# A change to a kernel

A Trainium2 kernel in raw Bass. Each change is traced through the code before it is run; then its result is given, and at the end why.

## The inputs

From the reference program:

~~~python
D_MODEL = 1024
BATCH = 1
SEQ = 512
DEPTH = 1
CONV_CH = D_MODEL
CONV_WIDTH = 31
HEAD_DIM = 64
N_Q_HEADS = D_MODEL // HEAD_DIM
N_KV_HEADS = N_Q_HEADS // 8
GROUP = N_Q_HEADS // N_KV_HEADS
WINDOW = 128
ROT_DIM = HEAD_DIM // 4
ROPE_THETA = 500000.0
W_CONV_COLS = 2 * CONV_CH
W_Q_COLS = N_Q_HEADS * HEAD_DIM
W_KV_COLS = N_KV_HEADS * HEAD_DIM
W_GATE_COLS = 2 * D_MODEL
IN_COLS = W_CONV_COLS + W_Q_COLS + 2 * W_KV_COLS + W_GATE_COLS
N_EXPERTS = 32
TOP_K = 4
D_EXPERT = D_MODEL
SWIGLU_LIMIT = 7.0
SWIGLU_ALPHA = 1.702
EXPERT_BLOCK = 128
RMS_EPS = 1e-5
LN_EPS = 1e-5
kernel_name = "hybrid_conformer_swa_sink_moe_block"
F32 = jnp.float32
_drawn_inputs = setup_inputs
def setup_inputs(seed: int = 0) -> dict:
    key = jax.random.key(seed)
    ks = jax.random.split(key, 20)
    L, D, C, E, F = DEPTH, D_MODEL, CONV_CH, N_EXPERTS, D_EXPERT
    nrm = lambda k, shape, fan: jax.random.normal(k, shape, F32) * (fan ** -0.5)
    x = jax.random.normal(ks[0], (BATCH, SEQ, D), F32)
    positions = jnp.broadcast_to(jnp.arange(SEQ, dtype=jnp.int32), (BATCH, SEQ))
    return {
        "x": x,
        "positions": positions,
        "g_mix_norm": 1.0 + 0.02 * jax.random.normal(ks[1], (L, D), F32),
        "w_in": nrm(ks[2], (L, D, IN_COLS), D),
        "w_dw": nrm(ks[3], (L, CONV_WIDTH, C), CONV_WIDTH),
        "b_dw": 0.01 * jax.random.normal(ks[4], (L, C), F32),
        "g_conv_ln": 1.0 + 0.02 * jax.random.normal(ks[5], (L, C), F32),
        "b_conv_ln": 0.01 * jax.random.normal(ks[6], (L, C), F32),
        "w_conv_out": nrm(ks[7], (L, C, D), C),
        "attn_sinks": 0.5 * jax.random.normal(ks[8], (L, N_Q_HEADS), F32),
        "w_attn_out": nrm(ks[9], (L, N_Q_HEADS * HEAD_DIM, D), N_Q_HEADS * HEAD_DIM),
        "w_out": nrm(ks[10], (L, D, D), D),
        "g_ffn_norm": 1.0 + 0.02 * jax.random.normal(ks[11], (L, D), F32),
        "w_router": nrm(ks[12], (L, D, E), D),
        "b_router": 0.01 * jax.random.normal(ks[13], (L, E), F32),
        "w_mlp1": nrm(ks[14], (L, E, D, 2 * F), D),
        "b_mlp1": 0.01 * jax.random.normal(ks[15], (L, E, 2 * F), F32),
        "w_mlp2": nrm(ks[16], (L, E, F, D), F),
        "b_mlp2": 0.01 * jax.random.normal(ks[17], (L, E, D), F32),
        "g_final": 1.0 + 0.02 * jax.random.normal(ks[18], (D,), F32),
    }
def setup_inputs(seed=0):
    import zlib
    import numpy as np
    out = dict(_drawn_inputs(seed))
    spreads = {}
    factors = {'b_conv_ln': 2.803, 'attn_sinks': 5.901, 'b_mlp1': 8.0, 'b_mlp2': 8.0, 'g_final': 2.906}
    for name, (base, spread) in spreads.items():
        noise = np.random.default_rng([zlib.crc32(name.encode()), seed]).standard_normal(out[name].shape)
        drawn = base * np.exp(spread * noise) if base else spread * noise
        out[name] = __import__('jax').numpy.asarray(drawn.astype(out[name].dtype))
    for name, factor in factors.items():
        out[name] = (out[name] * factor).astype(out[name].dtype)
    return out
~~~

## The kernel

This version passes the check below. Parts that the changes do not touch are left out, as marked.

~~~python
from contextlib import ExitStack
import numpy as np
import concourse.bass as bass
from concourse import mybir
F32 = mybir.dt.float32
F32R = mybir.dt.float32r
BF16 = mybir.dt.bfloat16
I32 = mybir.dt.int32
ALU = mybir.AluOpType
ACT = mybir.ActivationFunctionType
AX = mybir.AxisListType
P = 128
D = 1024
SEQ = 512
# ... lines 15 to 20 stand in the diff
KV = 2
HD = 64
WIN = 128
SCALE = HD ** -0.5
EPS = 1e-5
E = 32
TOPK = 4
CAP = 96
G = 32
NG = CAP // G
K_EACH = 4
PAIRS = KB // 2
FC = 256
LIMIT = 7.0
ALPHA = 1.702
# ... lines 36 to 51 stand in the diff
K_P = K_HALFPI + 1
K_E = K_P + 1
K_TILE = K_E + E
K_SEG = K_TILE + TT
K_W = K_SEG + P
B_TRI, B_ONE, B_SLOT = 0, 128, 256
HOT = NG * P + CAP
B_TOK = B_SLOT + HOT
B_W = B_TOK + TT * 3
V_DW, V_BDW, V_GLN, V_BLN, V_GMIX, V_BR = 0, 248, 256, 264, 272, 280
V_W = 281
TWO_PI = 2.0 * np.pi
PI_A = 6.28125
PI_B = float(np.floor((TWO_PI - PI_A) * 2**20) / 2**20)
# ... lines 66 to 72 stand in the diff
SKIPPED = 4096.0
class Tensors:
    pass
class Chain:
    def __init__(self, eng, sem):
        self.eng, self.sem, self.n = eng, sem, 0
    def add(self, ins):
        ins.then_inc(self.sem, 1)
        self.n += 1
    def sync(self, back=0, base=0):
        self.eng.wait_ge(self.sem, base + self.n - back)
    def link(self, ins, base=0):
        self.add(ins)
        self.sync(0, base)
def at(ap3, i):
    return ap3[:, bass.ds(i, 1), :].rearrange("p a n -> p (a n)")
# ... lines 89 to 92 left out
def rotated(t, j):
    return t.kT[:, j, WIN:] if j < KV else t.qT[:, j - KV, :]
def bias_part(x):
    return x % TT, x // TT, (0, 1, 2, 3, 6, 7, 0, 1)[x]
def gated_bias(pe, t, x):
    j, c, b = bias_part(x)
    pe.matmul(t.bank[b][:, :], t.gT[:, j, :], t.b2[:, c * SEQ:(c + 1) * SEQ], start=True, stop=True).then_inc(t.s_bias, 1)
# ... lines 100 to 102 left out
def dense_half(nc, t):
    bank = t.bank
    ident = t.kf[:, K_ID:K_ID + P]
    eps = t.eps[:, 0:1]
    with nc.Block() as block:
        @block.sync
        def _(sp):
# ... lines 110 to 115 left out
            with sp.Fori(1, C_KV // NSLOT) as r:
                for s in range(NSLOT):
                    sp.wait_ge(t.s_prod, (r - 1) * NSLOT + s + 1)
                    sp.dma_start(t.wring[:, s, :], t.d_dense[bass.ds(r * NSLOT + s, 1)].rearrange("a p n -> (a p) n")).then_inc(t.s_w[s], 16)
            for n in range(C_KV, C_GATE + NSLOT):
                if n != SKIP:
                    if n - NSLOT != SKIP:
                        sp.wait_ge(t.s_prod, used(n - NSLOT))
                    sp.dma_start(t.wring[:, n % NSLOT, :], t.d_dense[n]).then_inc(t.s_w[n % NSLOT], 16)
            with sp.Fori(C_GATE // NSLOT + 1, N_CHUNK // NSLOT) as r:
                for s in range(NSLOT):
                    sp.wait_ge(t.s_prod, (r - 1) * NSLOT + s)
                    sp.dma_start(t.wring[:, s, :], t.d_dense[bass.ds(r * NSLOT + s, 1)].rearrange("a p n -> (a p) n")).then_inc(t.s_w[s], 16)
            sp.wait_ge(t.s_prod, used(C_WOUT - 1))
# ... lines 130 to 135 left out
            sp.wait_ge(t.s_prod, used(N_CHUNK - 1))
# ... lines 137 to 141 left out
        @block.gpsimd
        def _(pool):
            pool.memset(t.cT[:, :, 0:HALO], 0.0).then_inc(t.s_zero, 1)
            pool.memset(t.kT[:, :, 0:WIN], 0.0).then_inc(t.s_zero, 1)
            pool.memset(t.v[:, 0, :], 0.0).then_inc(t.s_zero, 1)
            def weight_rest(slot, hi, count):
                pool.wait_ge(t.s_whi, count)
                pool.tensor_tensor(t.wlo[:, slot, :], t.wring[:, slot, :], hi.bitcast(F32), ALU.subtract).then_inc(t.s_wlo, 1)
            def rest(x, hi, lo, k, count):
                pool.wait_ge(t.s_hi, count)
                pool.tensor_tensor(lo[:, k, :], x[:, k, :], hi[:, k, :].bitcast(F32), ALU.subtract).then_inc(t.s_lo, 1)
            def add_rows(which, rows, k):
                if k > 1:
                    pool.wait_ge(t.s_csum, which * (KB - 1) + k - 1)
                total = t.csum[:, which, :]
                pool.tensor_tensor(total, rows[:, 0, :] if k == 1 else total, rows[:, k, :], ALU.add).then_inc(t.s_csum, 1)
            def add_conv(k):
                pool.wait_ge(t.s_conv, k + 1)
                add_rows(0, t.cv, k)
            for n in range(2):
# ... lines 162 to 177 stand in the diff
                i = n - C_GATE - I_MEAN - 1
                for j in range(2 * i, 2 * i + 2) if 0 <= i < 5 else ():
                    x = rotated(t, j)
                    if j == 0:
                        pool.wait_ge(t.s_evac, C_KV + KV)
                    if j >= 2:
# ... lines 184 to 191 stand in the diff
                weight_rest(n % NSLOT, upper(t, n), used(n))
                rest(t.mix, t.mix_hi, t.mix_lo, k, 2 * KB + k + 1)
            for n in range(C_WOUT + 2, N_CHUNK):
                weight_rest(n % NSLOT, upper(t, n), used(n))
        @block.scalar
        def _(act):
            act.dma_start(t.kb32[:, :], t.d_kb).then_inc(t.s_const, 16)
            act.dma_start(t.chan[:, :], t.d_chan).then_inc(t.s_const, 16)
# ... lines 200 to 202 left out
            def weight_upper(slot, hi, loaded):
                act.wait_ge(t.s_w[slot], loaded)
                act.activation(hi, t.wring[:, slot, :], ACT.Copy).then_inc(t.s_whi, 1)
            act.wait_ge(t.s_eps, 1)
            act.activation(t.nv1[:, 0:1], t.eps[:, 0:1], ACT.Sqrt).then_inc(t.s_root, 1)
# ... lines 208 to 210 left out
            for n in range(2):
                weight_upper(n, upper(t, n), 16)
            act.wait_ge(t.s_stat, 1)
            act.activation(t.rstd[:, :], bank[7][:, :], ACT.Sqrt, bias=eps).then_inc(t.s_root, 1)
            for k in range(KB):
                act.wait_ge(t.s_uT, k + 1)
                act.activation(t.u_hi[:, k, :], t.uT[:, k, :], ACT.Copy).then_inc(t.s_hi, 1)
# ... lines 218 to 252 stand in the diff
                for k in range(4 * (i - I_MEAN), 4 * (i - I_MEAN) + 4) if i in (I_MEAN, I_MEAN + 1) else ():
                    act.wait_ge(t.s_cent, k + 1)
                    act.activation(t.xT[:, k, :], t.cv[:, k, :], ACT.Square).then_inc(t.s_lnsq, 1)
                for k in range(4 * (i - I_VAR), 4 * (i - I_VAR) + 4) if i in (I_VAR, I_VAR + 1) else ():
                    act.wait_ge(t.s_lnt, k + 1)
                    act.activation(t.xT[:, k, :], t.cv[:, k, :], ACT.Sigmoid, bias=t.chan[:, V_BLN + k:V_BLN + k + 1],
                                   scale=t.chan[:, V_GLN + k:V_GLN + k + 1]).then_inc(t.s_lns, 1)
# ... lines 260 to 278 stand in the diff
                    act.wait_ge(t.s_pv, u)
                act.activation(t.pT[:, 0, :, :], halves(bank[4][:, :], P), ACT.Copy).then_inc(t.s_ept0, 1)
                act.wait_ge(t.s_pv, u + 1)
                act.activation(heads_of(t.o_hi, u), halves(bank[6][:, 0:2 * WIN], WIN), ACT.Copy).then_inc(t.s_eo, 1)
                if u + 2 < NU:
                    exponentials(u + 2)
                if u == 0:
                    weight_upper((C_COUT + 1) % NSLOT, upper(t, C_COUT + 1), 16 * loads(C_COUT + 1))
                elif u % 2 and u > 1:
                    n = C_COUT + (u + 1) // 2
                    act.wait_ge(t.s_prod, used(n - 2))
                    weight_upper(n % NSLOT, upper(t, n), 16 * loads(n))
            n = C_AOUT + 1
            act.wait_ge(t.s_prod, used(n - 2))
            weight_upper(n % NSLOT, upper(t, n), 16 * loads(n))
# ... lines 294 to 297 left out
            for n in range(C_AOUT + 2, N_CHUNK):
                act.wait_ge(t.s_prod, used(n - 2))
                weight_upper(n % NSLOT, upper(t, n), 16 * loads(n))
                k = n - C_AOUT - 2
                if k < KB:
                    act.wait_ge(t.s_merge, KB + k + 1)
                    act.activation(t.mix_hi[:, k, :], t.mix[:, k, :], ACT.Copy).then_inc(t.s_hi, 1)
            act.activation(t.nv1[:, 0:1], t.eps[:, 0:1], ACT.Sqrt).then_inc(t.s_root, 1)
            for j in range(TT):
# ... lines 307 to 309 left out
                act.activation(t.u2[:, j, :], t.h[:, j, :], ACT.Square, accum_out=t.ss[:, j:j + 1]).then_inc(t.s_ss, 1)
                act.wait_ge(t.s_ss, j + 1)
                act.activation(t.ss[:, j:j + 1], t.ss[:, j:j + 1], ACT.Sqrt, bias=eps, scale=1.0 / D).then_inc(t.s_root, 1)
            for j in range(TT):
                act.wait_ge(t.s_ut, 2 * j + 1)
                act.activation(t.u2T[:, 0:4, j * P:(j + 1) * P], halves(bank[2 * (j % 2)][:, :], P), ACT.Copy).then_inc(t.s_eut0, 1)
            act.wait_ge(t.s_top, 1)
            for j in range(TT):
                act.activation(t.gexp[:, j, :], t.logits[:, j, :], ACT.Exp, bias=t.nv1[:, j:j + 1]).then_inc(t.s_gexp, 1)
        @block.tensor
        def _(pe):
            def parts(out, lhs_hi, lhs_lo, rhs_hi, rhs_lo, start, stop):
                for i, (a, b) in enumerate(((lhs_hi, rhs_hi), (lhs_lo, rhs_hi), (lhs_hi, rhs_lo))):
                    mm = pe.matmul(out, a, b, start=start and i == 0, stop=stop and i == 2)
                return mm
            def product(out, s, hi, count, rhs_hi, rhs_lo, ks=range(KB), ready=False):
                pe.wait_ge(t.s_wlo, count)
                for k in ks:
                    if ready:
                        pe.wait_ge(t.s_lo, k + 1)
                    mm = parts(out, hi[:, k * P:(k + 1) * P], t.wlo[:, s, k * P:(k + 1) * P], rhs_hi[:, k, :], rhs_lo[:, k, :], k == 0, k == KB - 1)
                if KB - 1 in ks:
                    mm.then_inc(t.s_prod, 1)
# ... lines 333 to 339 stand in the diff
                    pe.wait_ge(t.s_masked, 2 * (u - 1))
                for x in range(2):
                    for half in range(2):
                        rows = slice(half * HD, half * HD + HD)
                        mm = pe.matmul(bank[2 * (u % 2) + half][:, x * 2 * WIN:(x + 1) * 2 * WIN], t.qT[rows, hp + x, blk * WIN:(blk + 1) * WIN],
                                       t.kT[rows, kv, blk * WIN:(blk + 2) * WIN], start=True, stop=True)
                mm.then_inc(t.s_score, 1)
# ... lines 347 to 351 left out
            for s in range(NSLOT):
                product(bank[s][:, :], s, upper(t, s), s + 1, t.u_hi, t.u_lo, ready=(s == 0))
            with pe.Fori(1, C_KV // NSLOT) as r:
                for s in range(NSLOT):
                    pe.wait_ge(t.s_evac, r * 4 + s - 3)
                    product(bank[s][:, :], s, upper(t, s), r * 4 + s + 1, t.u_hi, t.u_lo)
            for n in range(C_KV, SKIP):
                pe.wait_ge(t.s_evac, n - 3)
                product(bank[n % NSLOT][:, :], n % NSLOT, upper(t, n), used(n), t.u_hi, t.u_lo)
            for n in range(C_GATE, C_COUT):
                s, i = n % NSLOT, n - C_GATE
                if i == I_MEAN:
                    pe.wait_ge(t.s_csum, KB - 1)
                    pe.matmul(bank[6][:, :], t.kf[:, K_MEAN:K_MEAN + P], t.csum[:, 0, :], start=True, stop=True).then_inc(t.s_stat, 1)
                if i == I_VAR:
# ... lines 367 to 375 stand in the diff
                        mm = pe.transpose(bank[4][:, j * P:(j + 1) * P], t.vT[:, j * P:(j + 1) * P], ident)
                    mm.then_inc(t.s_vt, 1)
                if i >= I_MEAN:
                    for j in range(2 * (i - I_MEAN), min(2 * (i - I_MEAN) + 2, KB + KV)):
                        if j >= 2:
                            pe.wait_ge(t.s_rot, j - 1)
                        else:
                            pe.wait_ge(t.s_v, 1)
                        pe.matmul(bank[4 + j % 2][:, :], t.kf[:, K_ROT:K_ROT + P], rotated(t, j), start=True, stop=True).then_inc(t.s_swap, 1)
            def turn_probs(u):
                pe.wait_ge(t.s_prob, u + 1)
                for kt in (1, 0):
                    if u:
                        pe.wait_ge((t.s_ept0, t.s_ept1)[kt], u)
                    for x in range(4):
                        mm = pe.transpose(bank[4 + kt][:, x * P:(x + 1) * P], t.sm[:, u % 2, x, kt * P:(kt + 1) * P], ident)
                    mm.then_inc(t.s_pt, 1)
            def values(u):
                blk, kv = (u // 2) % 4, u // 8
                pe.wait_ge(t.s_ept0, u + 1)
# ... lines 396 to 401 stand in the diff
                                       t.pT[:, kt, 2 * half:2 * half + 2, :], start=(kt == 0), stop=(kt == 1))
                mm.then_inc(t.s_pv, 1)
            def half_product(x):
                n = C_COUT + x // 2
                if x < 2:
                    pe.wait_ge(t.s_lo, KB + 4 * x + 4)
# ... lines 408 to 414 stand in the diff
                turn_probs(u)
                if u:
                    half_product(u - 1)
                values(u)
            half_product(NU - 1)
            pe.wait_ge(t.s_masked, 2 * NU)
            pe.wait_ge(t.s_olo, NU)
            for n in range(C_AOUT, C_WOUT):
                if n >= C_AOUT + NSLOT:
                    pe.wait_ge(t.s_merge, KB + n - C_AOUT - NSLOT + 1)
                product(bank[n % NSLOT][:, :], n % NSLOT, upper(t, n), used(n), t.o_hi, t.o_lo)
            pe.wait_ge(t.s_merge, 2 * KB)
            for k in range(KB):
                n = C_WOUT + k
                pe.wait_ge(t.s_wlo, used(n))
                pe.wait_ge(t.s_lo, 2 * KB + k + 1)
                for j in range(TT):
                    for c in range(2):
                        tok, col = slice(j * P, (j + 1) * P), slice(c * SEQ, (c + 1) * SEQ)
                        mm = parts(bank[2 * j + c][:, :], t.mix_hi[:, k, tok], t.mix_lo[:, k, tok], upper(t, n)[:, col], t.wlo[:, n % NSLOT, col],
# ... lines 435 to 437 left out
                mm.then_inc(t.s_prod, 1)
# ... lines 439 to 481 left out
        @block.vector
        def _(dve):
# ... lines 484 to 490 left out
            dve.wait_ge(t.s_root, 2)
            step.link(dve.reciprocal(t.rstd[:, :], t.rstd[:, :]))
            for k in range(KB):
                dve.scalar_tensor_tensor(t.uT[:, k, :], t.xT[:, k, :], t.chan[:, V_GMIX + k:V_GMIX + k + 1], t.rstd[:, :],
# ... lines 495 to 499 left out
            step.link(dve.tensor_scalar(t.cos[:, :], t.cos[:, :], ROUND, None, ALU.subtract))
            for part in (PI_A, PI_B, PI_C):
                step.link(dve.scalar_tensor_tensor(t.ang[:, :], t.cos[:, :], -part, t.ang[:, :], ALU.mult, ALU.add))
            step.link(dve.tensor_scalar(t.ang[:, :], t.ang[:, :], 3.1415925, -3.1415925, ALU.min, ALU.max))
            dve.tensor_scalar(t.cos[:, :], t.ang[:, :], -1.0, None, ALU.mult).then_inc(t.s_ang, 1)
            dve.wait_ge(t.s_ang, 1)
            dve.tensor_tensor(t.cos[:, :], t.cos[:, :], t.ang[:, :], ALU.max).then_inc(t.s_ang, 1)
# ... lines 507 to 513 stand in the diff
                def weight(k):
                    return t.chan[:, bass.ds(i * TAPS + V_DW + k, 1)]
                dve.wait_ge(t.s_evac, i * 2 + 2)
# ... lines 517 to 529 stand in the diff
            for k in range(KB):
                dve.tensor_tensor(t.cv[:, k, :], t.cv[:, k, :], bank[6][:, :], ALU.subtract).then_inc(t.s_cent, 1)
            dve.wait_ge(t.s_rope, 2)
            dve.wait_ge(t.s_evac, C_KV + KV)
            for i in range(KB + KV):
                x = rotated(t, i)
                dve.wait_ge(t.s_swap, i + 1)
                step.link(dve.tensor_tensor(t.odd[:, :], bank[4 + i % 2][:, :], t.sin[:, :], ALU.mult))
                dve.wait_ge(t.s_xcos, i + 1)
                dve.tensor_tensor(x, t.xcos[:, i % 2, :], t.odd[:, :], ALU.add).then_inc(t.s_rot, 1)
                dve.wait_ge(t.s_rot, i + 1)
                if i == 2 * (I_VAR - I_MEAN) - 1:
                    dve.wait_ge(t.s_cent, KB)
                    dve.wait_ge(t.s_root, 3)
                    step.link(dve.reciprocal(t.rstd[:, :], t.rstd[:, :]))
                    for k in range(KB):
                        dve.tensor_tensor(t.cv[:, k, :], t.cv[:, k, :], t.rstd[:, :], ALU.mult).then_inc(t.s_lnt, 1)
            def masked(u):
                blk = (u // 2) % 4
# ... lines 549 to 555 stand in the diff
                    dve.tensor_tensor(t.sm[:, u % 2, 2 * half:2 * half + 2, :], halves(bank[2 * (u % 2) + half][:, :], 2 * WIN), mask,
                                      ALU.add).then_inc(t.s_masked, 1)
                dve.wait_ge(t.s_masked, 2 * (u + 1))
                mx, sinks = t.mx[:, u, :], t.sinks[:, 4 * (u // 8 * 2 + u % 2):4 * (u // 8 * 2 + u % 2) + 4]
                step.link(dve.tensor_reduce(mx, t.sm[:, u % 2, :, :], AX.X, ALU.max))
                step.link(dve.scalar_tensor_tensor(mx, mx, SCALE, sinks, ALU.mult, ALU.max))
                step.link(dve.tensor_scalar(t.negm[:, u, :], mx, -1.0, None, ALU.mult))
                dve.tensor_tensor(t.esink[:, u, :], sinks, t.negm[:, u, :], ALU.add).then_inc(t.s_max, 1)
# ... lines 564 to 566 left out
            def gate_conv(k):
                dve.wait_ge(t.s_prod, used(C_COUT + k))
                dve.tensor_tensor(t.mix[:, k, :], bank[7][:, :], t.gates[:, k, :], ALU.mult).then_inc(t.s_merge, 1)
            def probabilities(u):
                dve.wait_ge(t.s_exp, 5 * (u + 1))
                step.link(dve.tensor_tensor(t.rsum[:, u, :], t.rsum[:, u, :], t.esink[:, u, :], ALU.add))
                step.link(dve.reciprocal(t.rsum[:, u, :], t.rsum[:, u, :]))
                for x in range(4):
                    step.add(dve.tensor_scalar(t.sm[:, u % 2, x, :], t.sm[:, u % 2, x, :], t.rsum[:, u, x:x + 1], None, ALU.mult))
                step.sync()
                dve.sem_inc(t.s_prob, 1)
# ... lines 578 to 588 stand in the diff
                dve.wait_ge(t.s_pt, 2 * u + 1)
                if u:
                    dve.wait_ge(t.s_pv, u)
                dve.tensor_copy(t.pT[:, 1, :, :], halves(bank[5][:, :], P)).then_inc(t.s_ept1, 1)
                if u + 2 < NU:
                    masked(u + 2)
                if u + 1 < NU:
                    probabilities(u + 1)
# ... lines 597 to 601 left out
            for k in range(KB):
                dve.wait_ge(t.s_prod, used(C_AOUT + k))
                step.link(dve.tensor_tensor(t.odd[:, :], bank[(C_AOUT + k) % NSLOT][:, :], t.gates[:, KB + k, :], ALU.mult))
                dve.tensor_tensor(t.mix[:, k, :], t.mix[:, k, :], t.odd[:, :], ALU.add).then_inc(t.s_merge, 1)
                dve.wait_ge(t.s_merge, KB + k + 1)
            dve.wait_ge(t.s_x, 16)
            def residual(j):
                if j < TT - 1:
                    dve.wait_ge(t.s_rows, j + 1)
                else:
                    dve.wait_ge(t.s_prod, used(N_CHUNK - 1))
                for c in range(2):
                    dve.tensor_tensor(t.h[:, j, c * SEQ:(c + 1) * SEQ], t.h[:, j, c * SEQ:(c + 1) * SEQ], bank[2 * j + c][:, :], ALU.add).then_inc(t.s_h, 1)
            def normed(j):
                dve.wait_ge(t.s_root, 5 + j)
# ... lines 617 to 630 left out
            dve.tensor_scalar(t.lT[:, :], bank[4][:, 0:P], t.chan[:, V_BR:V_BR + 1], None, ALU.add).then_inc(t.s_lt, 1)
# ... lines 632 to 670 left out
            for m in range(2, -(-SEQ // CAP)):
# ... lines 672 to 710 left out
            dve.tensor_copy(t.first[:, :], bank[4][:, 0:P]).then_inc(t.s_efirst, 1)
def mixture(nc, t):
    bank = t.bank
    ident = t.kf[:, K_ID:K_ID + P]
    PT, PX, PY = (5, 0, 1), (3, 4), (6, 7)
    with nc.Block() as block:
        def expert_of(eng, i):
            return eng.value_load(t.lists[0:1, bass.ds(i, 1)], min_val=0, max_val=E - 1)
        def piece_count(eng):
            return eng.value_load(t.lists[0:1, P:P + 1], min_val=E, max_val=E + MORE)
        @block.sync
        def _(sp):
# ... lines 723 to 725 left out
            with sp.Fori(1, n) as i:
                e = expert_of(sp, i)
                for q in range(PAIRS):
                    sp.wait_ge(t.s_w1used, i * PAIRS + (q + 1 - PAIRS))
                    sp.dma_start(t.w1[:, 2 * q:2 * q + 2, :], t.d_w1[bass.ds(e, 1), q].rearrange("e p a n -> (e p) a n")).then_inc(t.s_w1[q], 16)
                for q in range(2):
                    sp.wait_ge(t.s_w2used, i * 2 + (q - 1))
                    sp.dma_start(t.w2[:, 2 * q:2 * q + 2, :, :],
                                 t.d_w2[bass.ds(e, 1), q].rearrange("e p j a n -> (e p) j a n")).then_inc(t.s_w2[q], 16)
# ... lines 735 to 739 left out
        @block.gpsimd
        def _(pool):
            n = piece_count(pool)
            def gather():
                pool.indirect_dma_start(out=t.xg[:, :], out_offset=None, in_=t.d_u2, in_offset=bass.IndirectOffsetOnAxis(ap=t.gidx[:, 0:1], axis=0),
                                        bounds_check=SEQ - 1, oob_is_err=False).then_inc(t.s_gather, 16)
# ... lines 746 to 749 left out
            with pool.Fori(0, n) as i:
# ... lines 751 to 757 left out
                pool.indirect_dma_start(out=t.d_y, out_offset=bass.IndirectOffsetOnAxis(ap=t.sidx[:, 0:1], axis=0), in_=t.ysb[:, :],
# ... lines 759 to 761 left out
        @block.scalar
        def _(act):
            n = piece_count(act)
            def turn(i):
                act.wait_ge(t.s_xt, i * 2 + 1)
                act.activation(t.xe[:, 0:4, :], halves(bank[PX[0]][:, 0:4 * CAP], CAP), ACT.Copy).then_inc(t.s_xe, 1)
            turn(0)
            with act.Fori(0, n) as i:
                act.wait_ge(t.s_spread, i + 1)
                act.wait_ge(t.s_hfree, i * NG + NG)
                for half in range(2):
                    act.activation(t.b1[:, half * FC:(half + 1) * FC], bank[PY[half]][:, FC:], ACT.Copy).then_inc(t.s_b1, 1)
                for g in range(NG):
                    act.wait_ge(t.s_glu, i * NG + g + 1)
                    act.activation(t.sig[:, g, :], t.hb[:, g, 0:FC], ACT.Sigmoid, scale=ALPHA).then_inc(t.s_sig, 1)
# ... lines 777 to 779 left out
                for g in range(NG):
# ... lines 781 to 784 left out
                    for c in range(4):
                        token = slice(c * G, (c + 1) * G)
                        out = act.activation(t.ysb[g * G:(g + 1) * G, c * FC:(c + 1) * FC], bank[PY[g % 2]][token, 0:FC], ACT.Copy,
                                             scale=t.sgate[token, bass.ds(i * NG + g, 1)])
                    out.then_inc(t.s_ysb, 1)
        @block.tensor
        def _(pe):
            n = piece_count(pe)
            def dispatch(i):
                e = expert_of(pe, i)
                pe.wait_ge(t.s_hot, i + 1)
                for g in range(NG):
                    for j in range(TT):
                        pe.matmul(bank[5][:, 4 * g:4 * g + 3], t.hot[:, j, g * P:(g + 1) * P], t.bring[:, j, bass.ds(e, 1), 3:6].rearrange("p a n -> p (a n)"),
                                  start=(j == 0), stop=(j == TT - 1))
                for j in range(TT):
                    mm = pe.matmul(bank[5][0:CAP, 32:39], t.hot[:, j, NG * P:], t.bring[:, j, bass.ds(e, 1), 0:7].rearrange("p a n -> p (a n)"),
# ... lines 802 to 893 left out
            with pe.Fori(0, n) as i:
# ... lines 895 to 897 left out
                tokens = pe.value_load(t.lists[0:1, bass.ds(i + 2 * P, 1)], min_val=0, max_val=SEQ)
# ... lines 899 to 902 left out
        @block.vector
        def _(dve):
# ... lines 905 to 908 left out
            def find(i, chain, base):
                e = expert_of(dve, i)
                for j in range(TT):
                    ins = dve.tensor_scalar(t.hot[:, j, :], t.kb[:, B_SLOT:B_SLOT + HOT], t.first[:, bass.ds(i, 1)],
                                            t.place[:, j, bass.ds(e, 1)], ALU.add, ALU.is_equal)
                    if j < TT - 1:
                        chain.add(ins)
                chain.sync(0, base)
                ins.then_inc(t.s_hot, 1)
            def slots(i, chain, base):
# ... lines 919 to 921 left out
                chain.sync(0, base)
                dve.wait_ge(t.s_slots, i + 2)
                row, spare = t.rowf[:, 7:8], t.rowf[:, 8:9]
                chain.add(dve.tensor_tensor(row, t.rowf[:, 0:1], t.rowf[:, 1:2], ALU.add))
                chain.link(dve.tensor_scalar(spare, t.rowf[:, 2:3], -SKIPPED, SKIPPED, ALU.mult, ALU.add), base)
                dve.scalar_tensor_tensor(t.gidx[:, :], row, 0.25, spare, ALU.mult, ALU.add).then_inc(t.s_gidx, 1)
                chain.add(dve.tensor_tensor(spare, spare, t.rowf[:, 6:7], ALU.add))
                chain.link(dve.tensor_tensor(t.slot[:, :, 0], t.slot[:, :, 0], t.slot[:, :, 1], ALU.add), base)
                chain.add(dve.tensor_tensor(t.srow[:, bass.ds(i, 1)], row, spare, ALU.add))
                chain.link(dve.tensor_tensor(t.sgate[:, bass.ds(i * NG, NG)], t.slot[:, :, 0], t.slot[:, :, 2], ALU.add), base)
            def pick(i):
                e = expert_of(dve, i)
                dve.tensor_copy(halves(t.pick[:, :], G), t.kf[:, bass.ds(e * 4 + K_ID, 4)].unsqueeze(2).to_broadcast([P, 4, G])).then_inc(t.s_pick, 1)
# ... lines 935 to 937 left out
            def gated(i, g, chain, base):
# ... lines 939 to 947 left out
                chain.link(dve.tensor_scalar(t.hb[:, g, FC:], t.hb[:, g, FC:], LIMIT, -LIMIT, ALU.min, ALU.max), base)
                dve.wait_ge(t.s_glu, i * NG + g + 1)
                chain.link(dve.scalar_tensor_tensor(t.a[:, g, :], t.hb[:, g, FC:], 1.0, t.hb[:, g, 0:FC], ALU.add, ALU.mult), base)
# ... lines 951 to 961 left out
            for x in range(2 * TT):
                j, c, b = bias_part(x)
                half = t.h[:, j, c * SEQ:(c + 1) * SEQ]
# ... lines 965 to 967 left out
            STEPS = 3 + 7 + 2 * NG
            with dve.Fori(0, n) as i:
                step, base = Chain(dve, t.s_step), i * STEPS
                find(i + 1, step, base)
                slots(i + 1, step, base)
# ... lines 973 to 976 left out
                dve.tensor_copy(t.sidx[:, :], t.srow[:, bass.ds(i, 1)]).then_inc(t.s_sidx, 1)
                for g in range(NG):
                    gated(i, g, step, base)
# ... lines 980 to 983 left out
                assert step.n == STEPS, step.n
# ... lines 985 to 991 left out
def finish(nc, t):
    with nc.Block() as block:
        @block.sync
# ... lines 995 to 1001 left out
        @block.scalar
        def _(act):
            act.activation(t.nv1[:, 0:1], t.eps[:, 0:1], ACT.Sqrt).then_inc(t.s_froot, 1)
            for j in range(TT):
                act.wait_ge(t.s_sum, (TOPK - 1) * TT + j + 1)
                act.activation(t.u2[:, j, :], t.h[:, j, :], ACT.Square, accum_out=t.ss[:, j:j + 1]).then_inc(t.s_fss, 1)
                act.wait_ge(t.s_fss, j + 1)
                act.activation(t.ss[:, j:j + 1], t.ss[:, j:j + 1], ACT.Sqrt, bias=t.eps[:, 0:1], scale=1.0 / D).then_inc(t.s_froot, 1)
        @block.vector
# ... lines 1011 to 1025 left out
def build(nc, io):
    with ExitStack() as ctx:
# ... lines 1028 to 1050 left out
        def sem(name):
            return ctx.enter_context(nc.semaphore(name))
# ... lines 1053 to 1056 left out
        t.d_u2 = nc.dram_tensor("u2_rows", (SEQ, D), F32, kind="Internal").ap()
# ... lines 1058 to 1060 left out
        t.qT = halves(big[:, 0:4096], SEQ)
        t.gates = halves(big[:, 4096:12288], SEQ)
        t.cT = halves(big[:, 12288:12288 + KB * CW], CW)
        t.cv = halves(big[:, 16640:20736], SEQ)
        t.kT = halves(big[:, 20736:22016], SEQ + WIN)
# ... lines 1066 to 1068 left out
        t.cv_hi = t.mix_hi = halves(big_r[:, 12288:16384], SEQ)
        t.cv_lo = halves(big_r[:, 16640:20736], SEQ)
        xT, xT_r = rounded("xT", [P, 4096])
        t.xT = halves(xT[:, :], SEQ)
        t.u2 = halves(xT[:, :], D)
        t.early = (t.u2, halves(big[:, 0:4096], D), halves(big[:, 4096:8192], D))
        t.o_lo = halves(xT_r[:, :], SEQ)
        uT, uT_r = rounded("uT", [P, 4096])
        t.uT = halves(uT[:, :], SEQ)
        t.h = halves(uT[:, :], D)
        t.o_hi = t.u_lo = halves(uT_r[:, :], SEQ)
# ... lines 1080 to 1086 left out
        t.mix = t.u2T = halves(mix[:, :], SEQ)
        t.u_hi = t.mix_lo = halves(mix_r[:, :], SEQ)
# ... lines 1089 to 1092 left out
        sm, sm_r = rounded("sm", [P, 2048])
        t.sm = sm[:, :].rearrange("p (u x n) -> p u x n", u=2, x=4)
        t.gffn, t.b2 = sm[:, 0:1024], sm[:, 1024:2048]
        t.gfin = t.gffn
        t.hi_early = (sm_r[:, 0:1024], sm_r[:, 1024:2048])
# ... lines 1098 to 1103 left out
        t.xcos = halves(angles[:, :], 512)
        t.hi_late = (rope_r[:, :], angles_r[:, :])
        t.rstd, t.odd, t.b1 = (sb(x, [P, 512]) for x in ("rstd", "odd", "b1"))
        t.kf, t.kb, t.chan = sb("kf", [P, K_W]), sb("kb", [P, B_W], BF16), sb("chan", [P, V_W])
        t.sinks, t.wr, t.eps = sb("sinks_sb", [P, HEADS]), sb("wr", [P, KB * E]), sb("eps", [P, 1])
        t.negm, t.rsum, t.esink, t.mx = (sb(x, [P, NU, 4]) for x in ("negm", "rsum", "esink", "mx"))
        t.ss, t.nv1, t.room = (sb(x, [P, TT]) for x in ("ss", "nv1", "room"))
        t.lT, t.diag, t.first = (sb(x, [P, P]) for x in ("lT", "diag", "first"))
        t.gT = halves(t.odd[:, :], P)
# ... lines 1113 to 1122 left out
        t.bank = [ctx.enter_context(nc.psum_tensor(f"bank{i}", [P, 512], F32)) for i in range(8)]
# ... lines 1124 to 1131 left out
        t.s_hi = sem("s_hi")
# ... lines 1133 to 1138 left out
        t.s_root = sem("s_root")
        t.s_ang = sem("s_ang")
        t.s_rope = sem("s_rope")
        t.s_prod = sem("s_prod")
        t.s_evac = sem("s_evac")
        t.s_gated = sem("s_gated")
        t.s_cent = sem("s_cent")
        t.s_lnt = sem("s_lnt")
        t.s_lns = sem("s_lns")
        t.s_ln = sem("s_ln")
        t.s_max = sem("s_max")
        t.s_exp = sem("s_exp")
# ... lines 1151 to 1164 left out
        t.s_rot = sem("s_rot")
        t.s_swap = sem("s_swap")
        t.s_conv = sem("s_conv")
# ... lines 1168 to 1173 left out
        t.s_lt = sem("s_lt")
        t.s_sel = sem("s_sel")
        t.s_gate = sem("s_gate")
        t.s_gT = sem("s_gT")
        t.s_acc = sem("s_acc")
        t.s_bias = sem("s_bias")
        t.s_diag = sem("s_diag")
        t.s_first = sem("s_first")
# ... lines 1182 to 1187 stand in the diff
        t.s_u2out = sem("s_u2out")
        t.s_list = sem("s_list")
        t.s_listrow = sem("s_listrow")
        t.s_rows = sem("s_rows")
        t.s_xcos = sem("s_xcos")
        t.s_lna = sem("s_lna")
        t.s_blank = sem("s_blank")
# ... lines 1195 to 1268 left out
def lay_out(a):
# ... lines 1270 to 1275 left out
    conv_value, conv_gate, wq, wk, wv, gates = np.split(w_in, np.cumsum([D, D, D, KV * HD, KV * HD]), axis=1)
    pairs = np.stack([blocks(conv_value), blocks(conv_gate)], 1).reshape(16, P, D)
    twice = np.concatenate([wk[:, 0:HD], wk[:, 0:HD], wk[:, HD:], wk[:, HD:]], 1)
    dense = np.concatenate([
        pairs, blocks(wq), blocks(twice), blocks(wv), np.zeros((1, P, D), np.float32), blocks(gates),
        blocks(a["w_conv_out"][0]), blocks(a["w_attn_out"][0]), a["w_out"][0].reshape(KB, P, D)])
    kf, kb = constants()
    w_dw = a["w_dw"][0].reshape(TAPS, KB, P).transpose(2, 1, 0).reshape(P, KB * TAPS)
    router_bias = np.tile(a["b_router"][0], TT).reshape(P, 1)
    chan = np.concatenate([w_dw] + [by_channel(a[x][0]) for x in ("b_dw", "g_conv_ln", "b_conv_ln", "g_mix_norm")] + [router_bias], 1)
    sinks = a["attn_sinks"][0].reshape(4, 2, 2).transpose(0, 2, 1).reshape(HEADS)
    b1 = a["b_mlp1"][0].reshape(E, 2, 4, FC).transpose(0, 2, 1, 3).reshape(4 * E, 2 * FC)
    return {
        "d_kf": kf, "d_kb": kb, "d_dense": dense, "d_chan": chan,
        "d_x": a["x"][0], "d_xT": a["x"][0].T.reshape(KB, P, SEQ).transpose(1, 0, 2),
        "d_pos": a["positions"].astype(np.int32).reshape(SEQ), "d_sinks": sinks,
# ... lines 1292 to 1297 left out
def kernel(**inputs):
# ... lines 1299 to 1303 left out
    io["out"] = nc.dram_tensor("out_rows", (SEQ, D), F32, kind="ExternalOutput").ap()
    build(nc, io)
    r = run(nc, [{f"in_{k}": v for k, v in arrays.items()}], core_ids=[0])
    return r.results[0]["out_rows"].reshape(1, SEQ, D)
~~~

## The check

Each version is built for the chip and then run in the instruction-level simulator with its race detector on. The run must end, and the outputs must be finite and agree with the reference within bounds. A version can fail by a data race, a semaphore race, a deadlock, NaN or inf, wrong values, a read of memory that it has not written, or a refusal by the build. The simulator fills memory that was never written with NaN and refuses most reads of bytes that still belong to an earlier tile.

## Change 1, to the kernel above

~~~diff
--- before.py
+++ after.py
@@ -15,6 +15,8 @@
 TT = SEQ // P
 KB = D // P
 TAPS = 31
+TAPS_V = 25
+TAPS_P = TAPS - TAPS_V
 HALO = TAPS - 1
 CW = SEQ + HALO
 HEADS = 16
@@ -36,16 +38,19 @@
 MORE = (SEQ * TOPK) // CAP
 NSLOT = 4
 LIST = 3
-I_MEAN, I_VAR = 10, 13
+I_MEAN, I_VAR = 7, 11
 NU = 16
 C_CONV, C_Q, C_KV, C_GATE, C_COUT, C_AOUT, C_WOUT, N_CHUNK = 0, 16, 24, 28, 44, 52, 60, 68
 SKIP = 27
+C_LATE = C_COUT - 2
 def used(n):
     return n + 1 if isinstance(n, int) and n < SKIP else n
 def loads(n):
     return n // NSLOT + 1 - (n > SKIP and n % NSLOT == SKIP % NSLOT)
 def upper(t, n):
-    return (t.hi_early if n < C_COUT else t.hi_late)[(used(n) - 1) % 2]
+    return (t.hi_early if n < C_LATE else t.hi_late)[(used(n) - 1) % 2]
+def gate_bank(n):
+    return {C_COUT - 3: 6, C_COUT - 2: 7, C_COUT - 1: 6}.get(n, n % NSLOT)
 K_ID, K_MEAN, K_ONE, K_ROT, K_MASK = 0, 128, 256, 384, 512
 K_FREQ = K_MASK + 512
 K_HALFPI = K_FREQ + 1
@@ -66,7 +71,10 @@
 PI_C = float(TWO_PI - PI_A - PI_B)
 ROUND = 1.5 * 2.0**23
 MASKED = -1e30
-CONV_SUM = (C_KV, C_KV + 1, C_KV + 2, C_GATE + 2, C_GATE + 5, C_GATE + 9, C_GATE + I_MEAN + 1)
+TAP_AT = {first + x: (block, x) for block, first in enumerate((4, 8, 12, 15, 19, 23, 26, 31)) for x in range(3)}
+TAP_AT.update({28: (6, 1), 29: (6, 2)})
+del TAP_AT[SKIP]
+SUM_AT = {18: (1, 2), 22: (3,), 30: (4, 5), 34: (6,), 35: (7,)}
 UNROUTED = 4096.0
 NOWHERE = 1024.0
 ROWS = SEQ * TOPK
@@ -162,16 +170,18 @@
                 weight_rest(n, upper(t, n), n + 1)
             for k in range(KB):
                 rest(t.uT, t.u_hi, t.u_lo, k, k + 1)
-            for n in range(2, NSLOT):
-                weight_rest(n, upper(t, n), n + 1)
-            with pool.Fori(1, C_KV // NSLOT) as r:
-                for s in range(NSLOT):
-                    weight_rest(s, upper(t, s), r * NSLOT + s + 1)
-            for n in range(C_KV, C_COUT):
+            def third_sum(i, part):
+                for x in range(max(1, 2 * part), 2 * part + 2):
+                    pool.wait_ge(t.s_tapped, i * TAPS_P + x + 1)
+                    pool.wait_ge(t.s_third, i * (TAPS_P - 1) + x - 1)
+                    pool.tensor_tensor(t.odd[:, :], t.odd[:, :], t.xcos[:, x % 2, :], ALU.add).then_inc(t.s_third, 1)
+            for n in range(2, C_COUT):
                 if n != SKIP:
                     weight_rest(n % NSLOT, upper(t, n), used(n))
-                if n in CONV_SUM:
-                    add_conv(CONV_SUM.index(n) + 1)
+                if n in TAP_AT:
+                    third_sum(*TAP_AT[n])
+                for k in SUM_AT.get(n, ()):
+                    add_conv(k)
                 for k in {I_MEAN + 2: range(1, 4), I_MEAN + 3: range(4, KB)}.get(n - C_GATE, ()):
                     pool.wait_ge(t.s_lnsq, k + 1)
                     add_rows(1, t.xT, k)
@@ -184,8 +194,10 @@
                         pool.wait_ge(t.s_rot, j - 1)
                     pool.tensor_tensor(t.xcos[:, j % 2, :], x, t.cos[:, :], ALU.mult).then_inc(t.s_xcos, 1)
             for k in range(KB):
+                if k == KB // 2:
+                    weight_rest(C_COUT % NSLOT, upper(t, C_COUT), used(C_COUT))
                 rest(t.cv, t.cv_hi, t.cv_lo, k, KB + k + 1)
-            for n in range(C_COUT, C_AOUT + 2):
+            for n in range(C_COUT + 1, C_AOUT + 2):
                 weight_rest(n % NSLOT, upper(t, n), used(n))
             for k in range(KB):
                 n = C_AOUT + 2 + k
@@ -218,35 +230,63 @@
             act.wait_ge(t.s_ang, 2)
             act.activation(t.sin[:, :], t.ang[:, :], ACT.Sin).then_inc(t.s_rope, 1)
             act.activation(t.cos[:, :], t.cos[:, :], ACT.Sin, bias=t.kf[:, K_HALFPI:K_HALFPI + 1], scale=-1.0).then_inc(t.s_rope, 1)
-            with act.Fori(0, C_Q // NSLOT) as r:
-                for s in range(NSLOT):
-                    act.wait_ge(t.s_prod, r * 4 + s + 1)
-                    if s % 2 == 0:
-                        act.activation(t.cT[:, bass.ds(r * 2 + s // 2, 1), HALO:CW].rearrange("p a n -> p (a n)"), bank[s][:, :], ACT.Copy).then_inc(t.s_evac, 1)
-                    else:
-                        act.activation(at(t.gates, r * 2 + s // 2 + KB), bank[s][:, :], ACT.Sigmoid).then_inc(t.s_evac, 1)
-                    weight_upper((s + 2) % 4, upper(t, s), (r + (s + 2) // 4) * 16 + 16)
-            with act.Fori(0, KB // NSLOT) as r:
-                for s in range(NSLOT):
-                    act.wait_ge(t.s_prod, r * 4 + s + C_Q + 1)
-                    act.activation(at(t.qT, r * 4 + s), bank[s][:, :], ACT.Copy).then_inc(t.s_evac, 1)
-                    weight_upper((s + 2) % 4, upper(t, s), (r + C_Q // 4 + (s + 2) // 4) * 16 + 16)
+            def taps(i, part):
+                for x in range(2 * part, 2 * part + 2):
+                    k = TAPS_V + x
+                    if x == 0:
+                        act.wait_ge(t.s_tap, i * (TAPS_V + 2) + 1)
+                    elif i or x > 2:
+                        act.wait_ge(t.s_third, i * (TAPS_P - 1) + max(x - 2, 0))
+                    act.activation(t.xcos[:, x % 2, :] if x else t.odd[:, :], t.cT[:, i, k:k + SEQ], ACT.Copy,
+                                   scale=t.chan[:, V_DW + i * TAPS + k:V_DW + i * TAPS + k + 1]).then_inc(t.s_tapped, 1)
+            for n in range(C_KV):
+                act.wait_ge(t.s_prod, n + 1)
+                source = bank[n % NSLOT][:, :]
+                if n >= C_Q:
+                    act.activation(t.qT[:, n - C_Q, :], source, ACT.Copy).then_inc(t.s_evac, 1)
+                elif n % 2 == 0:
+                    act.activation(t.cT[:, n // 2, HALO:CW], source, ACT.Copy).then_inc(t.s_evac, 1)
+                else:
+                    act.activation(t.gates[:, n // 2 + KB, :], source, ACT.Sigmoid).then_inc(t.s_evac, 1)
+                weight_upper((n + 2) % NSLOT, upper(t, n + 2), 16 * loads(n + 2))
+                if n + 2 in TAP_AT:
+                    taps(*TAP_AT[n + 2])
             for n, out in ((C_KV, t.kT[:, 0, WIN:]), (C_KV + 1, t.kT[:, 1, WIN:]), (C_KV + 2, t.vT[:, :])):
                 act.wait_ge(t.s_prod, n + 1)
                 act.activation(out, bank[n % NSLOT][:, :], ACT.Copy).then_inc(t.s_evac, 1)
                 m = n + 2 if n + 2 < SKIP else n + 3
                 weight_upper(m % NSLOT, upper(t, m), 16 * loads(m))
+                if m in TAP_AT:
+                    taps(*TAP_AT[m])
+            def exponentials(u):
+                act.wait_ge(t.s_max, u + 1)
+                for x in range(4):
+                    act.activation(t.sm[:, u % 2, x, :], t.sm[:, u % 2, x, :], ACT.Exp, bias=t.negm[:, u, x:x + 1],
+                                   scale=SCALE, accum_out=t.rsum[:, u, x:x + 1]).then_inc(t.s_exp, 1)
+                act.activation(t.esink[:, u, :], t.esink[:, u, :], ACT.Exp).then_inc(t.s_exp, 1)
+            def upper_rows(ks):
+                for k in ks:
+                    act.wait_ge(t.s_ln, k + 1)
+                    act.activation(t.cv_hi[:, k, :], t.cv[:, k, :], ACT.Copy).then_inc(t.s_hi, 1)
             for n in range(C_GATE, C_COUT):
                 i = n - C_GATE
                 if i == I_VAR:
                     act.wait_ge(t.s_stat, 3)
                     act.activation(t.rstd[:, :], bank[7][:, :], ACT.Sqrt, bias=eps).then_inc(t.s_root, 1)
+                if n == C_COUT - 2:
+                    exponentials(0)
                 act.wait_ge(t.s_prod, used(n))
                 if i >= KB:
                     act.wait_ge(t.s_gated, i - KB + 1)
-                act.activation(t.gates[:, i, :], bank[n % NSLOT][:, :], ACT.Sigmoid).then_inc(t.s_evac, 1)
+                act.activation(t.gates[:, i, :], bank[gate_bank(n)][:, :], ACT.Sigmoid).then_inc(t.s_evac, 1)
+                if n + 2 == C_LATE:
+                    act.wait_ge(t.s_rot, KB + KV)
                 if n + 2 < C_COUT:
                     weight_upper((n + 2) % NSLOT, upper(t, n + 2), 16 * loads(n + 2))
+                    if n + 2 in TAP_AT:
+                        taps(*TAP_AT[n + 2])
+                if n == C_COUT - 2:
+                    upper_rows(range(KB // 2))
                 if i == 0:
                     act.wait_ge(t.s_vt, 1)
                     act.activation(t.v[:, 1:, :], halves(bank[4][:, :], P), ACT.Copy).then_inc(t.s_v, 1)
@@ -260,19 +300,9 @@
                     act.wait_ge(t.s_lns, k + 1)
                     act.activation(t.cv[:, k, :], t.cv[:, k, :], ACT.Identity, bias=t.chan[:, V_BLN + k:V_BLN + k + 1],
                                    scale=t.chan[:, V_GLN + k:V_GLN + k + 1]).then_inc(t.s_lna, 1)
-            def exponentials(u):
-                act.wait_ge(t.s_max, u + 1)
-                for x in range(4):
-                    act.activation(t.sm[:, u % 2, x, :], t.sm[:, u % 2, x, :], ACT.Exp, bias=t.negm[:, u, x:x + 1],
-                                   scale=SCALE, accum_out=t.rsum[:, u, x:x + 1]).then_inc(t.s_exp, 1)
-                act.activation(t.esink[:, u, :], t.esink[:, u, :], ACT.Exp).then_inc(t.s_exp, 1)
-            exponentials(0)
-            for k in range(KB):
-                act.wait_ge(t.s_ln, k + 1)
-                act.activation(t.cv_hi[:, k, :], t.cv[:, k, :], ACT.Copy).then_inc(t.s_hi, 1)
-            act.wait_ge(t.s_rot, KB + KV)
             weight_upper(C_COUT % NSLOT, upper(t, C_COUT), 16 * loads(C_COUT))
             exponentials(1)
+            upper_rows(range(KB // 2, KB))
             for u in range(NU):
                 act.wait_ge(t.s_pt, 2 * u + 2)
                 if u:
@@ -333,7 +363,7 @@
             def scores(u):
                 hp, blk, kv = (u // 8) * 4 + (u % 2) * 2, (u // 2) % 4, u // 8
                 if u < 2:
-                    pe.wait_ge(t.s_evac, used(C_COUT - 3) if u == 0 else used(C_COUT - 1))
+                    pe.wait_ge(t.s_evac, used(C_COUT - 4))
                     pe.wait_ge(t.s_rot, KV + 2 if u == 0 else KV + KB)
                     pe.wait_ge(t.s_zero, 3)
                 if u >= 2:
@@ -367,9 +397,15 @@
                     pe.wait_ge(t.s_csum, 2 * (KB - 1))
                     pe.matmul(bank[7][:, :], t.kf[:, K_MEAN:K_MEAN + P], t.csum[:, 1, :], start=True, stop=True).then_inc(t.s_stat, 1)
                 pe.wait_ge(t.s_evac, n - 3 if n < C_GATE + 3 else n - NSLOT)
+                if n == C_COUT - 3:
+                    pe.wait_ge(t.s_cent, KB)
+                if n == C_COUT - 2:
+                    pe.wait_ge(t.s_root, 3)
                 if n == C_COUT - 1:
-                    scores(0)
-                product(bank[s][:, :], s, upper(t, n), used(n), t.u_hi, t.u_lo)
+                    pe.wait_ge(t.s_evac, used(C_COUT - 3))
+                product(bank[gate_bank(n)][:, :], s, upper(t, n), used(n), t.u_hi, t.u_lo)
+                if n >= C_COUT - 3 and n < C_COUT - 1:
+                    scores(n - C_COUT + 3)
                 if i == 0:
                     pe.wait_ge(t.s_evac, SKIP)
                     for j in range(TT):
@@ -396,6 +432,8 @@
                 pe.wait_ge(t.s_ept1, u + 1)
                 if u:
                     pe.wait_ge(t.s_olo, u)
+                else:
+                    pe.wait_ge(t.s_evac, used(C_COUT - 1))
                 for half in range(2):
                     for kt in range(2):
                         mm = pe.matmul(bank[6][half * HD:(half + 1) * HD, 0:2 * WIN], t.v[:, blk + kt, kv * HD:(kv + 1) * HD],
@@ -408,7 +446,6 @@
                 elif x % 2 == 0:
                     pe.wait_ge(t.s_merge, x // 2)
                 product(bank[7][:, :], n % NSLOT, upper(t, n), used(n), t.cv_hi, t.cv_lo, ks=range(x % 2 * 4, x % 2 * 4 + 4))
-            scores(1)
             for u in range(NU):
                 if u + 2 < NU:
                     scores(u + 2)
@@ -507,7 +544,7 @@
             dve.wait_ge(t.s_zero, 1)
             with dve.Fori(0, KB) as i:
                 conv = Chain(dve, t.s_tap)
-                base = i * (TAPS + 1)
+                base = i * (TAPS_V + 2)
                 row, even, odd = at(t.cv, i), bank[5][:, :], bank[6][:, :]
                 def tap(k):
                     return t.cT[:, bass.ds(i, 1), k:k + SEQ].rearrange("p a n -> p (a n)")
@@ -517,13 +554,15 @@
                 conv.link(dve.tensor_tensor(tap(HALO), tap(HALO), at(t.gates, i + KB), ALU.mult), base)
                 conv.add(dve.tensor_scalar(even, tap(0), weight(0), t.chan[:, bass.ds(i + V_BDW, 1)], ALU.mult, ALU.add))
                 conv.add(dve.tensor_scalar(odd, tap(1), weight(1), None, ALU.mult))
-                for k in range(2, TAPS):
+                for k in range(2, TAPS_V):
                     acc = odd if k % 2 else even
                     conv.sync(1, base)
-                    conv.add(dve.scalar_tensor_tensor(row if k == TAPS - 1 else acc, tap(k), weight(k), acc, ALU.mult, ALU.add))
+                    conv.add(dve.scalar_tensor_tensor(row if k == TAPS_V - 1 else acc, tap(k), weight(k), acc, ALU.mult, ALU.add))
                 conv.sync(0, base)
-                assert conv.n == TAPS + 1
-                dve.tensor_tensor(row, odd, row, ALU.add).then_inc(t.s_conv, 1)
+                conv.link(dve.tensor_tensor(row, odd, row, ALU.add), base)
+                assert conv.n == TAPS_V + 2
+                dve.wait_ge(t.s_third, i * (TAPS_P - 1) + TAPS_P - 1)
+                dve.tensor_tensor(row, row, t.odd[:, :], ALU.add).then_inc(t.s_conv, 1)
                 dve.wait_ge(t.s_conv, i + 1)
                 dve.sem_inc(t.s_gated, 1)
             dve.wait_ge(t.s_stat, 2)
@@ -549,7 +588,7 @@
                 mask = t.kf[:, K_MASK + 256 * (blk == 0):K_MASK + 256 * (blk == 0) + 256].unsqueeze(1).to_broadcast([P, 2, 2 * WIN])
                 dve.wait_ge(t.s_score, u + 1)
                 if u == 0:
-                    dve.wait_ge(t.s_prod, used(C_COUT - 1))
+                    dve.wait_ge(t.s_prod, used(C_COUT - 3))
                 if u >= 2:
                     dve.wait_ge(t.s_pt, 2 * (u - 1))
                 for half in range(2):
@@ -578,11 +617,9 @@
             def silu(k):
                 dve.wait_ge(t.s_lna, k + 1)
                 dve.tensor_tensor(t.cv[:, k, :], t.cv[:, k, :], t.xT[:, k, :], ALU.mult).then_inc(t.s_ln, 1)
-            for k in range(KB // 2):
+            for k in range(KB):
                 silu(k)
             masked(0)
-            for k in range(KB // 2, KB):
-                silu(k)
             probabilities(0)
             masked(1)
             for u in range(NU):
@@ -1182,6 +1219,8 @@
         t.s_efirst = sem("s_efirst")
         t.s_dve = sem("s_dve")
         t.s_tap = sem("s_tap")
+        t.s_third = sem("s_third")
+        t.s_tapped = sem("s_tapped")
         t.s_zero = sem("s_zero")
         t.s_scat = sem("s_scat")
         t.s_x = sem("s_x")
~~~

### Trace

1. Hunks in order.
- Constants: `TAPS_V = 25`, `TAPS_P = 6`. `I_MEAN, I_VAR` go from 10, 13 to 7, 11. `C_LATE = 42`. `gate_bank` sends chunks 41, 42, 43 to banks 6, 7, 6. `TAP_AT` and `SUM_AT` replace `CONV_SUM`.
- Pool: `third_sum` on `t.odd`, `t.xcos`, `s_third`; one unrolled loop 2..43; chunk 44's `weight_rest` moves between rest rows 3 and 4.
- Scalar: `taps` writes `odd`/`xcos` with `s_tapped`; evacuation loops unrolled; `exponentials(0)` and half of `upper_rows` move into n=42; the `s_rot` wait moves to n=40.
- Tensor: waits before chunks 41, 42, 43; `scores(0)`, `scores(1)` follow products 41, 42; `values(0)` gains an evac wait.
- Vector: 25 taps, two final adds, `s_third` wait; masked(0) waits for product 41; all silu rows come first. Two new semaphores.

2. Tap tables. Blocks start at 4, 8, 12, 15, 19, 23, 26, 31, three parts each. Block 6 would be 26, 27, 28; the update gives 28:(6,1), 29:(6,2) and 27 is deleted. Scalar uses key n+2 up to 25, then m = 26, 28, 29 for n = 24, 25, 26, then 30..43. Pool uses n directly. All 24 parts appear once on both engines.

3. Chain count per block: one gating link, two adds, taps 2..24 (23), one link = 27 = `TAPS_V + 2`. The last tap, 24, is even, so `acc` is even and goes to `row`; `conv.sync(0, base)` precedes `row = odd + row`, and the link precedes `row + t.odd`. Scalar covers taps 25..30; the widest read is columns 30:542, and CW is 542. The scale column `i * TAPS + k` matches the layout of `chan`.

4. Can scalar read `cT` before gating? x=0 waits `s_tap >= i*27+1`, exactly the gating of block i; x=1..5 follow in the same queue. The vector engine waited `s_zero` 1 first, so the halo is ordered too.

5. Is `t.odd` overwritten early? Block i's x=0 write waits for gating i, issued only after `dve.wait_ge(t.s_conv, i + 1)` of the block before, which follows the read of `odd`, itself after `s_third` 5i. Closed.
`xcos` slots: x=1 and x=2 wait for 5i (previous block finished), x=3 for 5i+1 (the add of x=1), x=4 for 5i+2, x=5 for 5i+3. Each is the reader of the same slot. Pool waits `s_tapped` 6i+x+1, and 5i+x-1 for its own previous write of `odd`, which the GpSimd page asks for only across cores but is present anyway.

6. Block 0, x=1 and x=2, has no wait. `xcos` lies over `angles`. Do readers of the angle remain? The vector engine's read ends in `s_ang` 2, and scalar waits for that before its Sin; its own read comes before the evacuations that gating waits for (`s_evac` 2), and scalar waits for that gating at x=0. Gating follows too. The placement of `t.ang` and `t.vT` stands in left-out lines, so an alias of `vT` with `angles` or `odd` cannot be excluded; nothing printed shows one.

7. Does the ring of engines stall? Block 1 starts on scalar at n=6 and needs block 0 finished: `third_sum(0,2)` runs at Pool 6, whose upper part and taps scalar made at n=4. Middle: scalar n=21 needs block 4, summed at Pool 21, fed at scalar n=19; Pool 18 waits `s_conv` 3, block 2, summed at Pool 14. Pool 22 waits for block 3, summed at 17. Last: scalar n=29 needs block 6, summed at Pool 29, fed at n=26. Pool 30, 34, 35 wait for blocks 5, 6, 7, summed at 25, 29, 33. No cycle.

8. Mean at n=35. Tensor waits `s_csum` 7, from Pool 35 after `weight_rest(35)`, which needs scalar n=33. Bank 6 is free since all conv blocks are done; bank 5 likewise before swap j=1. Centring then squares at scalar n=35, 36; Pool 37 sums rows 1..3, Pool 38 rows 4..7; tensor n=39 waits 14. Pool 38 needs `s_rot` 3, 4 for xcos only after the sums.

9. Rotation. Tensor swaps run 0,1 at n=35 through 8,9 at n=39; Pool xcos pairs at 36..40. Tensor n=38, j=7 waits `s_rot` 6, needing xcos 5 at Pool 38 and swap 5 at tensor 37. Vector i=7 then waits `s_root` 3, made by scalar at the top of n=39 from `s_stat` 3, issued by tensor before product 39. Swap 9 waits `s_rot` 8, incremented before that stall. Scalar n=40 waits `s_rot` 10: swaps at n=39, xcos at Pool 40, whose upper part was made at scalar n=38. It terminates.

10. Early use of `hi_late`. Upper 42 has index 41 % 2 = 1, `angles_r`; upper 43 has 0, `rope_r`. Both follow `s_rot` 10, after the last reads of xcos, sin and cos. Upper 44 reuses index 1 after scalar's wait on product 43; upper 45 at u=0 follows the same wait. Pool's reads precede the products through `s_wlo`.

11. Does masked(0) overwrite live weights in `sm`? First half is `hi_early[0]`, last holding chunk 41; masked(0) waits `used(C_COUT - 3)` = 41. Chunk 40's half is covered by the same count.

12. Banks. Chunk 41 to bank 6 waits `s_cent` 8, the vector reads. Chunk 42 to bank 7 waits `s_root` 3, scalar's read. Chunk 43 to bank 6 waits evac 41. scores(0) in banks 0, 1 needs evacuation of 40 and 37; scores(1) in 2, 3 needs 38 and 39; the wait is 40. `values(0)` takes bank 6 after evac 43, and half_product(0) takes bank 7 later in the same in-order engine. Turning into banks 4, 5 follows `s_rot` 10 in scores(1).

13. Tail stalls. Scalar n=42 waits `s_max` 1 before product 42. Vector reaches masked(0) after eight silu rows; their `s_lna` values come at scalar n=39, 40. scores(0) and product 41 need nothing from scalar n=42. Pool rests rows 0..3 after upper_rows at n=42, then needs upper 44, after product 43; product 43 needs lower 43 from Pool before the rest loop. exponentials(1) needs `s_max` 2, after probabilities(0) at `s_exp` 5. Rows 4..7 follow.
`s_lo` 12 and 16 in half_product keep their meaning. `cv_hi` over `cT` comes after all taps.

14. Operands: Copy with a [P,1] scale already appears for `ysb`; Pool touches only SBUF; `gate_bank` keeps one bank per product.

15. Weighing: no fault in the printed lines. The riskiest new access is scalar's write of `t.odd` and `t.xcos` during the convolution, closed by `act.wait_ge(t.s_tap, i * (TAPS_V + 2) + 1)` and the `s_third` waits. The remaining doubt is a left-out alias. The forecast is a pass.

Verdict before the run: it passes the check (chance of passing: 83 in 100).

### Result

The version passed the check. It also gave the right result on a Trainium2 chip.

## Why change 1 passed

A near version deadlocked:

~~~text
DeadlockException: Deadlock detected!
simulate(): machine quiescent with 53 timeline(s) still parked — deadlock:
  core 0 I-1677: parked on SemWait { wait: SyncWait { sync_type: semaphore, id: 107, ant_name: Some("s_wlo"), wait_mode: sem_ge_imm, wait_value: Some(32), wait_reg: None }, receive_overhead_ns: 29 }
  core 0 I-1694: parked on DeviceAcq
~~~

From that version to this one:

~~~diff
--- before.py
+++ after.py
@@ -284,8 +284,8 @@
                 if n + 2 < C_COUT:
                     weight_upper((n + 2) % NSLOT, upper(t, n + 2), 16 * loads(n + 2))
+                    if n + 2 in TAP_AT:
+                        taps(*TAP_AT[n + 2])
                 if n == C_COUT - 2:
                     upper_rows(range(KB // 2))
-                    if n + 2 in TAP_AT:
-                        taps(*TAP_AT[n + 2])
                 if i == 0:
                     act.wait_ge(t.s_vt, 1)
~~~

The easiest break is the feed of the tap products to Pool. Block 7 sits in `TAP_AT` at chunks 31, 32 and 33, so scalar must issue it at n = 29, 30 and 31. That holds because `if n + 2 in TAP_AT:` with `taps(*TAP_AT[n + 2])` stands under `if n + 2 < C_COUT:`.

In the near version the call stands under `if n == C_COUT - 2:`, where n + 2 is 44, a key `TAP_AT` lacks. Block 7 is never issued, and `s_tapped` stops at 7 * 6 = 42. Pool at n = 31 finishes `weight_rest`, bringing `s_wlo` to 31, then waits in `third_sum(7, 0)` for `s_tapped` 7 * 6 + 1 + 1 = 44. It never reaches `weight_rest` of chunk 32. The tensor engine's product of chunk 32 waits for `s_wlo` 32, exactly the value on which I-1677 is parked. I-1694 on `DeviceAcq` is likely another instruction stalled behind; the message does not name its engine.

The rule comes from the code: each `s_tapped` wait needs its scalar increment, issued ahead of everything on scalar that depends on Pool's work behind that wait. The buffers stay ordered by the `s_tap` wait at x = 0 and the `s_third` waits in `taps`, and by the vector engine's wait for `s_third` before it reads `t.odd`.

The trace in hindsight. The forecast was right. Steps 2 and 7 decided it: step 2 matched scalar's keys to Pool's for all 24 parts, 30..43 included, and step 7 followed the last block, "scalar n=29 needs block 6, summed at Pool 29, fed at n=26". Recounted, both hold. Step 6 rested on left-out lines for the placement of `t.ang` and `t.vT`; the pass and the right result on the chip show no harmful alias in that layout. Those results also settle the stall doubts of steps 9 and 13 for this version.

To carry over. When work is fed from one engine to another by a chunk table, check that the producer's call sits under a condition true for every key, the last block's included, and compare the final semaphore total with the consumer's last wait.
